# A change to a kernel

A Trainium2 kernel in raw Bass. Each change is traced through the code before it is run; then its result is given, and at the end why.

## The inputs

From the reference program:

~~~python
D_MODEL = 1024
BATCH = 1
SEQ = 512
DEPTH = 1
DEC_BATCH = 8
DEC_SEQ = 8
PAST_LEN = 2048
PAGE_SIZE = 128
HEAD_DIM = 64
MIX_WIDTH = D_MODEL
A_WIDTH = MIX_WIDTH // 2
B_WIDTH = MIX_WIDTH - A_WIDTH
A_HEADS = A_WIDTH // HEAD_DIM
B_HEADS = B_WIDTH // (2 * HEAD_DIM)
B_VDIM = 2 * HEAD_DIM
DILATIONS = ((128, 1), (512, 4), (2048, 16))
WINDOW_MAX = 2048
BAND_BLOCK = 128
D_FF = ((8 * D_MODEL // 3 + 127) // 128) * 128
ROPE_THETA = 10000.0
LN_EPS = 1e-5
RMS_EPS = 1e-5
DEEPNORM_ALPHA = (2.0 * DEPTH) ** 0.25
DEEPNORM_BETA = (8.0 * DEPTH) ** -0.25
FFN_RES = 0.5
N_ADA = 9
QKV_SPLITS = (A_WIDTH, 2 * A_WIDTH, 3 * A_WIDTH,
              3 * A_WIDTH + 2 * B_HEADS * HEAD_DIM,
              3 * A_WIDTH + 4 * B_HEADS * HEAD_DIM)
QKV_WIDTH = 3 * A_WIDTH + 4 * B_HEADS * HEAD_DIM + B_HEADS * B_VDIM
kernel_name = "hybrid_dilated_diff_attn_decoder_step"
_drawn_inputs = setup_inputs
def setup_inputs(seed: int = 0) -> dict:
    key = jax.random.key(seed)
    ks = jax.random.split(key, 24)
    f32 = jnp.float32
    n_pages = PAST_LEN // PAGE_SIZE
    n_pool = (DEC_BATCH * n_pages * 5) // 4
    w_buf = min(WINDOW_MAX, PAST_LEN)
    def nrm(k, shape, scale=1.0):
        return jax.random.normal(k, shape, f32) * scale
    perm = jax.random.permutation(ks[8], n_pool)
    page_table = perm[: DEC_BATCH * n_pages].reshape(DEC_BATCH, n_pages).astype(jnp.int32)
    return {
        "x_prompt": nrm(ks[0], (BATCH, SEQ, D_MODEL)),
        "x_sample": nrm(ks[1], (DEC_BATCH, DEC_SEQ, D_MODEL)),
        "c_prompt": nrm(ks[2], (BATCH, D_MODEL)),
        "c_sample": nrm(ks[3], (DEC_BATCH, D_MODEL)),
        "cache_win_k": nrm(ks[4], (DEPTH, DEC_BATCH, w_buf, A_HEADS, HEAD_DIM)),
        "cache_win_v": nrm(ks[5], (DEPTH, DEC_BATCH, w_buf, A_HEADS, HEAD_DIM)),
        "cache_diff_k": nrm(ks[6], (DEPTH, n_pool, PAGE_SIZE, B_HEADS, 2, HEAD_DIM)),
        "cache_diff_v": nrm(ks[7], (DEPTH, n_pool, PAGE_SIZE, B_HEADS, B_VDIM)),
        "page_table": page_table,
        "ln_g": 1.0 + nrm(ks[9], (DEPTH, 3, D_MODEL), 0.02),
        "ln_b": nrm(ks[10], (DEPTH, 3, D_MODEL), 0.02),
        "w_ada": nrm(ks[11], (DEPTH, D_MODEL, N_ADA * D_MODEL), D_MODEL ** -0.5),
        "b_ada": nrm(ks[12], (DEPTH, N_ADA * D_MODEL), 0.02),
        "ffn1_w_in": nrm(ks[13], (DEPTH, D_MODEL, 2 * D_FF), D_MODEL ** -0.5),
        "ffn1_w_out": nrm(ks[14], (DEPTH, D_FF, D_MODEL), DEEPNORM_BETA * D_FF ** -0.5),
        "ffn2_w_in": nrm(ks[15], (DEPTH, D_MODEL, 2 * D_FF), D_MODEL ** -0.5),
        "ffn2_w_out": nrm(ks[16], (DEPTH, D_FF, D_MODEL), DEEPNORM_BETA * D_FF ** -0.5),
        "w_qkv": nrm(ks[17], (DEPTH, D_MODEL, QKV_WIDTH), D_MODEL ** -0.5),
        "w_o": nrm(ks[18], (DEPTH, MIX_WIDTH, D_MODEL), DEEPNORM_BETA * MIX_WIDTH ** -0.5),
        "diff_lambda": nrm(ks[19], (DEPTH, 4, HEAD_DIM), 0.1),
        "subln_g": 1.0 + nrm(ks[20], (DEPTH, B_VDIM), 0.02),
    }
def setup_inputs(seed=0):
    import zlib
    import numpy as np
    out = dict(_drawn_inputs(seed))
    spreads = {}
    factors = {'diff_lambda': 3.619, 'subln_g': 29.619, 'cache_win_k': 3.828, 'cache_win_v': 3.541}
    for name, (base, spread) in spreads.items():
        noise = np.random.default_rng([zlib.crc32(name.encode()), seed]).standard_normal(out[name].shape)
        drawn = base * np.exp(spread * noise) if base else spread * noise
        out[name] = __import__('jax').numpy.asarray(drawn.astype(out[name].dtype))
    for name, factor in factors.items():
        out[name] = (out[name] * factor).astype(out[name].dtype)
    return out
~~~

## The kernel

This version passes the check below. Parts that the changes do not touch are left out, as marked.

~~~python
import math
from contextlib import ExitStack
import concourse.bass as bass
import numpy as np
from concourse import mybir
F32 = mybir.dt.float32
F32R = mybir.dt.float32r
I32 = mybir.dt.int32
ALU = mybir.AluOpType
ACT = mybir.ActivationFunctionType
AX_X = mybir.AxisListType.X
ds = bass.ds
P = 128
D = 1024
DB = D // P
NPR = 512
PT_ = NPR // P
NB = 8
NS = 8
NSM = NB * NS
T = NPR + NSM
# ... lines 22 to 26 left out
NC_ = 1 + NB
# ... lines 28 to 30 left out
QW = 512
E = 64
PAST = 2048
PAGE = 128
NPAGE = PAST // PAGE
# ... lines 36 to 40 left out
MASKED = -1e30
WCH = HB * P
# ... lines 43 to 48 left out
A_TILES = A_EVERY + A_REST
A_KEYS = A_TILES * P
A_CHUNKS = (3, 3, 2, 2)
B_CHUNKS = (4, 4, 4, 4)
KV_TILES = A_TILES + NPAGE
RING = KV_TILES // 2
NEWW = 2 * NSM - NS
def constants():
# ... lines 57 to 64 left out
    def log_count(delta):
# ... lines 66 to 68 left out
        return np.where(n > 0, np.log(np.maximum(n, 1)), MASKED).astype(np.float32)
    row, col = np.arange(P)[:, None], np.arange(NPR)[None, :]
    delta = row + (NPR - P) - col
    causal = np.where(delta >= 0, 0.0, MASKED).astype(np.float32)
    every = (np.arange(A_EVERY)[:, None] + STEP * np.arange(P)[None, :]).ravel()
    g, q = np.divmod(np.arange(P), REST_Q)
    rest = (PAST - DENSE + A_EVERY + np.arange(A_REST)[:, None] + (STEP * g + A_REST * q)[None, :]).ravel()
# ... lines 76 to 85 stand in the diff
    }
def build(nc, x_prompt, x_sample, c_prompt, c_sample, win_k, win_v, diff_k, diff_v, page_table, ln_g, ln_b,
          w_ada, b_ada, f1_in, f1_out, f2_in, f2_out, w_qkv, w_o, diff_lambda, subln_g,
          ident_d, rope_d, mask_a_d, mask_b_d, past_a_d, new_ab_d,
          y_prompt, y_sample, wkp, wvp, wks, wvs, dkp, dvp, dks, dvs):
    with ExitStack() as ctx:
        sems = {}
        def sem(name):
            if name not in sems:
                sems[name] = ctx.enter_context(nc.semaphore(name))
            return sems[name]
        at = [nc.sbuf_base + (-nc.sbuf_base) % 64]
        def place(name, shape, dt=F32, offset=None):
            size = int(np.prod(shape[1:])) * 4
            where = at[0] if offset is None else offset
            if offset is None:
                at[0] += (size + 63) // 64 * 64
            assert where + size <= nc.sbuf_usable_end, name
            return nc.alloc_sbuf_tensor_at(name, shape, dt, offset=where), where + (size + 63) // 64 * 64
        ident, _ = place("ident", [P, P])
# ... lines 106 to 109 left out
        stat, _ = place("stat", [P, 64])
# ... lines 111 to 121 left out
        wlo, treg = place("wlo", [P, 2, WCH], F32R)
# ... lines 123 to 145 left out
        QT, o = place("QT", [P, 8, T], offset=freg)
        KT, o = place("KT", [P, 8, T], offset=o)
        V, o = place("V", [P, 2, PT_ + 1, QW], offset=o)
        PTo = o
# ... lines 150 to 169 stand in the diff
        VH0, o = place("VH0", [P, PT_, P], offset=o)
        PP, o = place("PP", [P, 4, NPR], offset=o)
        QP, o = place("QP", [P, 2, 2, P], offset=o)
# ... lines 173 to 176 left out
        assert o <= treg
# ... lines 178 to 208 left out
        ps = ctx.enter_context(nc.psum_tensor("ps", [P, 8, 512], F32))
        block = ctx.enter_context(nc.Block())
        def pairs(eng, n, body, tail=0, head=1):
# ... lines 212 to 270 left out
        def fuse_affine(st):
            eng = nc.gpsimd
            a, b = modT[:, 3 * st + 1, :, :], modT[:, 3 * st, :, :]
            wide = lambda c: colT[:, c + (st - 1) * DB:c + st * DB].unsqueeze(2).to_broadcast([P, DB, NC_])
# ... lines 275 to 353 left out
        def first_pool():
            eng = nc.gpsimd
            eng.wait_ge(sem("cols"), 2)
            for half in range(2):
# ... lines 358 to 361 left out
                wide = lambda i: modT[:, i, ds_, 1:NC_].unsqueeze(3).to_broadcast([P, 4, NB, NS])
# ... lines 363 to 365 left out
        def modulate_vector(st):
# ... lines 367 to 369 left out
            for d in range(DB):
# ... lines 371 to 380 left out
                if d == 3:
                    eng.wait_ge(sem("step_shi"), st + 2)
                    upper, low = sample_parts(st)
# ... lines 384 to 486 left out
        def quarters_pool():
            eng = nc.gpsimd
            eng.wait_ge(sem("ada_used"), 2 * NM)
            split = lambda ap: ap.rearrange("p d (b s) -> p d b s", s=NS)
            for k in range(2):
                rows_ = slice(4 * k, 4 * k + 4)
                wide = lambda i: modT[:, i, rows_, 1:NC_].unsqueeze(3).to_broadcast([P, 4, NB, NS])
# ... lines 494 to 508 left out
        def modulate_pool_sums():
# ... lines 510 to 512 left out
            split = lambda ap: ap.rearrange("p d (b s) -> p d b s", s=NS)
            wide = lambda i: modT[:, i, :, 1:NC_].unsqueeze(3).to_broadcast([P, DB, NB, NS])
# ... lines 515 to 529 left out
        def modulate_pool(st):
# ... lines 531 to 534 left out
            wide = lambda i: modT[:, i, :, 1:NC_].unsqueeze(3).to_broadcast([P, DB, NB, NS])
# ... lines 536 to 546 left out
        def project_tensor(st, ph, xhi, xlo):
# ... lines 548 to 555 left out
            def variance(d):
                pe.wait_ge(sem("step_sq"), st * DB + d + 1)
                for j in range(4):
                    r, c = quarter(j)
                    m = pe.matmul(ps[r, 5, 0:TQ], one_d[:, 0:32], squares(st)[:, d, c], start=(d == 0), stop=(d == DB - 1),
                                  tile_position=(0, 32 * j))
                m.then_inc(sem("step_var"), 1)
            def mean_quarters(x, first):
                for j in range(4):
                    r, c = quarter(j)
                    m = pe.matmul(ps[r, 4, 0:TQ], one_d[:, 0:32], x[:, c], start=first, stop=not first,
                                  tile_position=(0, 32 * j), skip_group_check=True)
# ... lines 568 to 830 left out
        A11, S2, S3, S1, A12, S4, A22 = range(7)
# ... lines 832 to 1279 left out
        def first_products(i, half):
# ... lines 1281 to 1284 left out
            for k in range(DB):
                for j in range(4):
                    m = pe.matmul(ps[32 * j:32 * j + 32, 4 + i, half * P:(half + 1) * P], cT[:, k, :],
                                  w[:, k, j * P:(j + 1) * P], start=(k == 0), stop=(k == DB - 1),
                                  tile_position=(0, 32 * j))
# ... lines 1290 to 1320 left out
        def ada_products(i, kh):
# ... lines 1322 to 1326 left out
            for k in range(4 * kh, 4 * kh + 4):
                for j in range(4):
                    m = pe.matmul(ps[32 * j:32 * j + 32, 4 + i % 2, 0:256], cT[:, k, :],
                                  wada[n % 4][:, k % 4, j * 256:(j + 1) * 256], start=(k == 0), stop=(k == DB - 1),
                                  tile_position=(0, 32 * j))
# ... lines 1332 to 1563 left out
        def qkv_tensor():
# ... lines 1565 to 1567 left out
            for g in range(6):
                for c in range(4):
                    if 4 * g + c >= BY_SLICE:
# ... lines 1571 to 1574 left out
                        for t in range(PT_ + 1):
                            if c == 0 and 5 * g + t >= 6:
                                g0, t0 = divmod(5 * g + t - 6, 5)
# ... lines 1578 to 1626 left out
        def qkv_vector():
            eng = nc.vector
            both = tmp[0:NSM, 3, 0:QW]
# ... lines 1630 to 1637 left out
            def rotate(g, t):
# ... lines 1639 to 1643 left out
                if t == PT_:
                    add_samples(g, both).then_inc(sem("both"), 1)
                    eng.wait_ge(sem("both"), ROTS.index(g) + 1)
# ... lines 1647 to 1661 left out
                eng.tensor_tensor(o[:, :, 1, :], q(0)[:, :, 1, :], q(1)[:, :, 0, :], ALU.add).then_inc(sem("rot"), 1)
# ... lines 1663 to 1674 left out
            sample_v(5)
        QUARTERS = 8
        LAG = 5
# ... lines 1678 to 1687 stand in the diff
            return 16 * (b * (DMAS[0][c] + DMAS[1][c]) + DMAS[0][c] + m * DMAS[1][c])
        def first_tile(i):
            return sum(CH[k // 4][k % 4] for k in range(i))
        def ring_tile(i, k):
            return (first_tile(i) + k) % RING
        def freed_quarters(b, i):
# ... lines 1694 to 1696 left out
            run, tile = divmod(old, KV_TILES)
            return QUARTERS * run + max(k for k in range(QUARTERS) if first_tile(k) <= tile) + 1
        def positive(n):
            return not isinstance(n, int) or n > 0
        def back(b, i, lag):
            return (b, i - lag) if i >= lag else (b - 1, i - lag + QUARTERS)
        def alive(b):
            return not isinstance(b, int) or 0 <= b < NB
        def mixer_of(b, run):
            return run if not isinstance(b, int) else int(b >= 4)
# ... lines 1707 to 1720 left out
        def turn_of(pm, b, i):
            return QUARTERS * b + i if pm == 0 else 16 + 4 * b + i // 2
# ... lines 1723 to 1736 left out
        LAST = NB - 1
        VALUES_LAST = 1
        def attend_loads():
# ... lines 1740 to 1745 left out
            def load(b, i, is_v):
# ... lines 1747 to 1756 left out
                if last:
                    eng.wait_ge(sem("d_kt"), 4 * (QUARTERS * LAST + 6))
                    eng.wait_ge(sem("v_landed3"), landed_at(LAST, 0, 3))
                elif free and is_v:
                    eng.wait_ge(sem("d_pv"), free)
# ... lines 1762 to 1765 left out
                if m == 0:
                    r0 = ring_tile(i, 0)
# ... lines 1768 to 1771 left out
                    eng.dma_start(ring[:, r0:r0 + n, :], src).then_inc(s, 16)
# ... lines 1773 to 1778 left out
        def attend_sync(load):
            eng = nc.sync
            def body(b, run):
                for i in quarters(b):
# ... lines 1783 to 1785 left out
                    if b == NB and vi > 5:
                        vi = 13 - vi
                    if alive(vb) and (vb, vi) not in ((0, 0), (0, 1), (0, 2), (0, 3)):
                        load(vb, vi, 1)
            each_sequence(body)
        def attend_pool():
            eng = nc.gpsimd
            eng.memset(stat[:, 6:7], 0.0).then_inc(sem("d_zero"), 1)
# ... lines 1794 to 1800 stand in the diff
                for i in quarters(b):
                    if not alive(b):
                        continue
                    m, c = divmod(i, 4)
                    n = QUARTERS * b + i
                    if c == 0:
                        if positive(n - 4):
# ... lines 1808 to 1816 stand in the diff
                            eng.wait_ge(sem("p_score"), n - 2)
                        for h in range(2):
                            r = slice(h * E, (h + 1) * E)
                            eng.tensor_copy(QP[r, h, q % 2, :],
                                            QT[r, ds(b, 1), q * P:(q + 1) * P].rearrange("p a t -> p (a t)")).then_inc(sem("p_query"), 1)
                        eng.wait_ge(sem("p_query"), n + 2)
                    if pm == 1 and i == 6 or pm == 0 and i in (2, 6):
                        hd = head_of(pm, b, i)
                        if positive(heads_before(pm, b)):
# ... lines 1826 to 1835 left out
        def attend_tensor():
# ... lines 1837 to 1839 left out
            def turn_keys(b, i, f):
                m, c = divmod(i, 4)
                nt, kw = CH[m][c], P
# ... lines 1843 to 1845 left out
                if positive(2 * q + f // 2):
                    pe.wait_ge(sem("d_kcv" if f % 2 else "d_kca"), 2 * q + f // 2)
                for k in range(nt):
                    mm = pe.transpose(ps[:, f % 2, k * kw:(k + 1) * kw], k_ring[:, ring_tile(i, k), f * P:(f + 1) * P], ident[0:kw, 0:kw])
                mm.then_inc(sem("d_kt"), 1)
            def scores(b, i):
                m, c = divmod(i, 4)
# ... lines 1853 to 1870 stand in the diff
                m, c = divmod(i, 4)
                u = 2 * b + m
                if bank == 3 and not new and positive(prompt_turns):
                    pe.wait_ge(sem("p_copied"), prompt_turns)
                if c == 0 and not new:
                    pe.wait_ge(sem("d_exp"), u + 1)
# ... lines 1877 to 1890 stand in the diff
                mm.then_inc(sem("d_pt"), 1)
            def tile_of(b, i, k):
                if isinstance(b, int) and (b, i) == (LAST, 7):
                    return k_ring[:, VALUES_LAST + k, :]
                return v_ring[:, ring_tile(i, k), :]
            def values(b, i):
# ... lines 1897 to 1915 stand in the diff
            def prompt_scores(b, i):
                q = i // 2
                n, w = QUARTERS * b + i, (q + 1) * P
                pe.wait_ge(sem("p_query"), n + 2)
                if positive(n):
# ... lines 1921 to 1923 left out
                for h in range(2):
                    r = slice(h * E, (h + 1) * E)
                    pe.matmul(ps[:, 5 + h, 0:w], QP[r, h, q % 2, :], KT[r, ds(b, 1), 0:w].rearrange("p a t -> p (a t)"), start=True,
                              stop=True, tile_position=(h * E, 0)).then_inc(sem("p_score"), 1)
            def prompt_turn(b, i, pm, lb, li):
                h, q = step_of(pm, i)
                r = turn_of(pm, b, i)
                pe.wait_ge(sem("p_norm"), r + 1)
                if positive(r):
# ... lines 1933 to 1939 stand in the diff
                mm.then_inc(sem("p_turn"), 1)
            def prompt_values_both(b):
                pe.wait_ge(sem("p_copied"), QUARTERS * b + QUARTERS)
                pe.wait_ge(sem("p_values"), 2 * b + 2)
                if positive(2 * b):
                    pe.wait_ge(sem("p_out"), 2 * b)
                for kt in range(PT_):
                    for h, (w, x) in enumerate(((VH0, PTp0), (VH1, PTp1))):
                        mm = pe.matmul(ps[h * E:(h + 1) * E, 7, kt * P:NPR], w[:, kt, 0:E], x[:, kt, kt * P:NPR], start=(kt == 0),
                                       stop=(kt == PT_ - 1), tile_position=(0, h * E), skip_group_check=True)
                mm.then_inc(sem("p_pv"), 2)
            def prompt_values(b):
# ... lines 1952 to 1958 left out
                for kt in range(PT_):
                    mm = pe.matmul(ps[:, 7, kt * P:NPR], VH0[:, kt, :], PTp0[:, kt, kt * P:NPR], start=(kt == 0), stop=(kt == PT_ - 1),
                                   skip_group_check=True)
                mm.then_inc(sem("p_pv"), 1)
            def mean_head(squares_):
                for j in range(PT_):
                    mm = pe.matmul(ps[32 * j:32 * j + 32, 7, 0:P], one_v[:, 0:32], squares_[:, j * P:(j + 1) * P], start=True,
                                   stop=True, tile_position=(0, 32 * j))
                mm.then_inc(sem("r_mean"), 1)
            def spread_head(inverse):
                for j in range(PT_):
                    mm = pe.matmul(ps[:, 7, j * P:(j + 1) * P], sel[:, j, :], inverse[:, 0:P], start=True, stop=True)
                mm.then_inc(sem("r_mean"), 1)
            def body(b, run):
                for i in quarters(b):
                    lb, li = back(b, i, LAG)
                    if alive(b):
                        turn_keys(b, i, 0)
                        if isinstance(b, int) and b == 0 and i == 0:
                            wait_value(pe, 5, PT_ - 1)
                        turn_keys(b, i, 1)
                        if isinstance(b, int) and b == 0 and i == 0:
                            wait_value(pe, 5, PT_)
                    if i % 4 == 1 and alive(b - 1):
                        pe.wait_ge(sem("d_on"), 2 * (b - 1) + i // 4 + 1)
                        pe.transpose(ps[:, 4, P:2 * P], On[:], ident[:]).then_inc(sem("d_ot"), 1)
# ... lines 1985 to 1993 stand in the diff
                    if alive(b):
                        turn_keys(b, i, 2)
                        turn_keys(b, i, 3)
                    if alive(b) and i % 4 == 0:
                        scores_new(b, i)
                    if alive(tb) and is_turn(mixer_of(tb, run), ti):
                        prompt_turn(tb, ti, mixer_of(tb, run), lb, li)
                    if alive(lb):
                        values(lb, li)
                    if alive(b):
                        scores(b, i)
                    if ti == QUARTERS - 1 and alive(tb) and mixer_of(tb, run) == 0:
# ... lines 2006 to 2009 left out
                    if norm_head(b, i, run, 3):
                        pe.wait_ge(sem("r_sq"), b - 4)
                        mean_head(rms)
                    if norm_head(b, i, run, 6):
                        pe.wait_ge(sem("r_rs"), b - 4)
                        spread_head(rms)
            for b in range(NB):
                body(b, int(b >= 4))
# ... lines 2018 to 2035 stand in the diff
                    spread_head(rms_last)
                values(LAST, i)
            turn_out(1)
        def attend_scalar():
            eng = nc.scalar
            col = lambda k, i: stat[:, k + i % 4:k + i % 4 + 1]
            def evacuate(b, i, f):
# ... lines 2043 to 2047 left out
                eng.activation(KC[:, f, 0:w], ps[:, 0, 0:w], ACT.Copy).then_inc(sem("d_kca"), 1)
            def prompt_exp(b, i, pm):
                n, w = QUARTERS * b + i, (step_of(pm, i)[1] + 1) * P
                eng.wait_ge(sem("p_neg"), n + 1)
                eng.activation(PP[:, i % 4, 0:w], PP[:, i % 4, 0:w], ACT.Exp, bias=col(12, i), scale=1.0,
                               accum_out=col(16, i)).then_inc(sem("p_exp"), 1)
            def prompt_copy(b, i, pm):
                h, q = step_of(pm, i)
                eng.wait_ge(sem("p_turn"), turn_of(pm, b, i) + 1)
                free = heads_before(pm, b)
                if q == 0 and positive(free):
                    eng.wait_ge(sem("p_pv"), free)
                src = ps[:, 3, 0:(q + 1) * P].rearrange("p (k t) -> p k t", t=P)
                eng.activation(turned(pm, i)[:, 0:q + 1, q * P:(q + 1) * P], src, ACT.Copy).then_inc(sem("p_copied"), 1)
# ... lines 2062 to 2089 stand in the diff
                    if alive(b):
                        evacuate(b, i, 2)
                        prompt_exp(b, i, mixer_of(b, run))
                    if alive(tb) and is_turn(mixer_of(tb, run), ti):
                        prompt_copy(tb, ti, mixer_of(tb, run))
                    if i % 4 == 0 and alive(tb):
                        exp(tb, ti // 4)
                    if norm_head(b, i, run, 3):
                        eng.wait_ge(sem("p_out"), b + 4)
                        eng.activation(rms, QT[:, ds(b - 1, 1), 0:NPR].rearrange("p a t -> p (a t)"), ACT.Square).then_inc(sem("r_sq"), 1)
                    if norm_head(b, i, run, 4):
                        eng.wait_ge(sem("r_mean"), 2 * b - 9)
                        eng.activation(rms[:, 0:P], ps[:, 7, 0:P], ACT.Sqrt, bias=stat[:, 5:6], scale=1.0).then_inc(sem("r_std"), 1)
# ... lines 2103 to 2120 stand in the diff
            def evacuate(b, i, f):
                m, c = divmod(i, 4)
                w, q = chunk_keys(m, c), QUARTERS * b + i
                eng.wait_ge(sem("d_kt"), 4 * q + f + 1)
                if f == 1 and positive(q):
                    eng.wait_ge(sem("d_sc"), q)
                eng.tensor_copy(KC[:, f, 0:w], ps[:, 1, 0:w]).then_inc(sem("d_kcv"), 1)
            def prompt_top(b, i, pm):
# ... lines 2129 to 2133 left out
                eng.tensor_tensor_reduce(out=PP[:, i % 4, 0:w], in0=ps[:, 5 + i % 2, 0:w], in1=mask, scale=1.0, scalar=MASKED,
                                         op0=ALU.add, op1=ALU.max, accum_out=col(8, i)).then_inc(sem("p_max"), 1)
                eng.wait_ge(sem("p_max"), n + 1)
                eng.tensor_scalar(col(12, i), col(8, i), -1.0, None, ALU.mult).then_inc(sem("p_neg"), 1)
            def prompt_norm(b, i, pm):
# ... lines 2139 to 2141 left out
                eng.reciprocal(col(20, i), col(16, i)).then_inc(sem("p_rl"), 1)
# ... lines 2143 to 2146 left out
                elif h == 1:
                    eng.tensor_scalar(own, own, col(20, i), stat[:, 3:4], ALU.mult, ALU.mult).then_inc(sem("p_second"), 1)
                    eng.wait_ge(sem("p_second"), 4 * b - 16 + q + 1)
                    eng.scalar_tensor_tensor(out=first, in0=first, scalar=col(20, i - 1), in1=own,
                                             op0=ALU.mult, op1=ALU.add).then_inc(sem("p_norm"), 1)
            def prompt_out(b, pm):
# ... lines 2153 to 2172 stand in the diff
                        evacuate(b, i, 1)
                    if c == 1 and alive(b - 1):
                        eng.wait_ge(sem("d_ot"), u - 1)
                        turned_o = ps[:, 4, P:2 * P].rearrange("p (f x) -> p f x", f=4)
                        cols = ds(b * NS + NPR - NS, NS)
                        if m == 0:
                            for h in range(2):
                                r = slice(h * E, (h + 1) * E)
                                eng.tensor_copy(QT[r, 0:4, cols], turned_o[r, :, h * NS:(h + 1) * NS]).then_inc(sem("d_out"), 1)
                        else:
                            eng.tensor_scalar(part[:], turned_o[:, :, NS:2 * NS], stat[:, 3:4], None, ALU.mult).then_inc(sem("d_out"), 1)
                            eng.wait_ge(sem("d_out"), 2 * (u - 2) + 1)
                            eng.tensor_tensor(QT[:, 4:8, cols], part[:], turned_o[:, :, 0:NS], ALU.add).then_inc(sem("d_out"), 1)
                    if isinstance(b, int) and b == 4 and i == 0:
                        eng.wait_ge(sem("mask_landed"), 16)
                    if alive(b):
# ... lines 2189 to 2196 stand in the diff
                            eng.wait_ge(sem("d_snew"), u + 1)
                            if isinstance(b, int) and b == 0:
                                eng.wait_ge(sem("tables"), 4 * 16)
                            eng.tensor_tensor(S[m][:, o:o + NSM], ps[:, 5, 0:NSM], new_ab[:, m, NSM - NS - b * NS:2 * NSM - NS - b * NS],
                                              ALU.add).then_inc(sem("d_new"), 1)
# ... lines 2202 to 2223 stand in the diff
                    if norm_head(b, i, run, 7):
                        eng.wait_ge(sem("r_mean"), 2 * b - 8)
# ... lines 2226 to 2236 stand in the diff
            cols = slice(LAST * NS + NPR, LAST * NS + NPR + NS)
            def keep_first():
                eng.wait_ge(sem("d_ot"), 2 * LAST + 1)
                for h in range(2):
                    r = slice(h * E, (h + 1) * E)
                    eng.tensor_copy(QT[r, 0:4, cols], turned_o[r, :, h * NS:(h + 1) * NS]).then_inc(sem("d_out"), 1)
            def keep_second():
                eng.wait_ge(sem("d_ot"), 2 * LAST + 2)
                eng.tensor_scalar(part[:], turned_o[:, :, NS:2 * NS], stat[:, 3:4], None, ALU.mult).then_inc(sem("d_out"), 1)
                eng.wait_ge(sem("d_out"), 4 * LAST + 3)
                eng.tensor_tensor(QT[:, 4:8, cols], part[:], turned_o[:, :, 0:NS], ALU.add).then_inc(sem("d_out"), 1)
            def invert():
                eng.wait_ge(sem("r_std"), 4)
                eng.reciprocal(rms_last[:, 0:P], rms_last[:, 0:P]).then_inc(sem("r_rs"), 1)
            def lower(d):
                eng.wait_ge(sem("m_hhi"), d + 1)
                eng.tensor_tensor(hlo[:, d, :], QT[:, d, :], hhi[:, d, :].bitcast(F32), ALU.subtract).then_inc(sem("m_hlo"), 1)
# ... lines 2254 to 2261 stand in the diff
            lower(0)
            keep_second()
            lower(1)
# ... lines 2265 to 2268 left out
            head = QT[:, LAST, 0:NPR]
# ... lines 2270 to 2272 left out
            eng.reciprocal(tmp[:, 1, 0:4 * NSM], tmp[:, 1, 0:4 * NSM]).then_inc(sem("m_rms"), 1)
# ... lines 2274 to 2300 left out
            eng.wait_ge(sem("d_out"), 4 * LAST + 2)
            eng.wait_ge(sem("d_pv"), QUARTERS * LAST + 6)
# ... lines 2303 to 2307 left out
            eng.wait_ge(sem("d_out"), 4 * NB)
# ... lines 2309 to 2460 left out
~~~

## The check

Each version is built for the chip and then run in the instruction-level simulator with its race detector on. The run must end, and the outputs must be finite and agree with the reference within bounds. A version can fail by a data race, a semaphore race, a deadlock, NaN or inf, wrong values, a read of memory that it has not written, or a refusal by the build. The simulator fills memory that was never written with NaN and refuses most reads of bytes that still belong to an earlier tile. The race detector takes semaphore waits and drains, with what follows from them, as order. Queue order serves between TensorE's matmuls and transposes, except in the row-tile case below; on another engine it does not order a compute instruction's write after an earlier compute instruction's read, whatever the distance. It also counts as data races, when nothing orders them, two engines on one PSUM bank and 32-partition quadrant, reads included; two matmuls from different row tiles of one tiling mode into one bank and quadrant; and two Pool instructions in which different Q7 cores both read or both write the same 16 partitions, the cores being counted from each operand's start partition. A wait on an engine's compute instruction covers its earlier compute instructions. Most reads of SBUF or PSUM bytes last written under another tensor's name are refused, padding included.

## Change 1, to the kernel above

~~~diff
--- before.py
+++ after.py
@@ -76,10 +76,14 @@
     keys = np.concatenate([every, rest])
     query = (np.arange(P) % NS)[:, None]
     past = log_count(PAST + query - keys[None, :])
+    low = (np.arange(P) % 32 < 2 * NS)[:, None]
+    pieces = np.split(past, np.cumsum(np.array(A_CHUNKS) * P)[:-1], axis=1)
+    past = np.concatenate([np.where(low, pieces[0], pieces[1]), np.where(low, pieces[2], pieces[3])], axis=1)
     new = np.full((P, 2, NEWW), MASKED, np.float32)
     own = query - np.arange(NS)[None, :]
     new[:, 0, NSM - NS:NSM] = log_count(own)
     new[:, 1, NSM - NS:NSM] = np.where(own >= 0, 0.0, MASKED)
+    new[~low[:, 0]] = MASKED
     return {
         "ident": np.eye(P, dtype=np.float32), "rope": rope.reshape(P, -1),
         "mask_a": log_count(delta), "mask_b": causal, "past_a": past, "new_ab": new.reshape(P, -1),
@@ -150,20 +154,22 @@
         rot, o = place("rot", [P, PT_ + 1, QW], offset=o)
         rab, o = place("rab", [P, 2, QW], offset=o)
         PTd, o3 = place("PTd", [P, NPAGE + 1, P], offset=PTo)
-        S0, o3 = place("S0", [P, A_KEYS + NSM], offset=o3)
+        S0, o3 = place("S0", [P, A_KEYS // 2 + NSM], offset=o3)
         assert o3 <= o
         k_ring, o4 = place("k_ring", [P, RING, QW], offset=o)
         ropet, _ = place("ropet", [P, PT_ + 1, 2, E // 2], offset=o + (RING - 1) * QW * 4)
         pair, _ = place("pair", [P, DB, 2 * NSM], F32R, offset=o + (RING - 3) * QW * 4)
         mask_a, o = place("mask_a", [P, NPR], offset=o4)
-        past_a, o = place("past_a", [P, A_KEYS], offset=o)
+        past_a, o = place("past_a", [P, A_KEYS // 2], offset=o)
         v_ring, o = place("v_ring", [P, RING, QW], offset=hreg)
         KC, o = place("KC", [P, 4, QW], offset=o)
-        QB, o = place("QB", [P, 2, 4, 32], offset=o)
         On, o = place("On", [P, P], offset=o)
         part, o = place("part", [P, 4, NS], offset=o)
         assert o <= hend
-        S1, o = place("S1", [P, PAST + NSM], offset=treg)
+        S1, o = place("S1", [P, PAST // 2 + NSM], offset=treg)
+        fold_max, o = place("fold_max", [P, 4, 32], offset=o)
+        fold_sum, o = place("fold_sum", [P, 4, 32], offset=o)
+        QB, o = place("QB", [P, 2, 2, 4, 32], offset=o)
         assert o <= hreg
         S = (S0, S1)
         PTp0, o = place("PTp0", [P, PT_, NPR], offset=wreg[0])
@@ -1678,10 +1684,15 @@
         DRAIN = 6
         HEADS = 4 * 2 + 4
         CH = (A_CHUNKS, B_CHUNKS)
-        WID = (A_KEYS, PAST)
+        WID = (A_KEYS // 2, PAST // 2)
+        HR = 2 * NS
         DMAS = ((1, 1, 1, 1), (4, 4, 4, 4))
         def tile0(m, c):
             return sum(CH[m][:c])
+        def pair_tile(m, c):
+            return CH[m][0] if c >= 2 else 0
+        def turned_ahead(u, c):
+            return 3 * u + (2 if c >= 2 else 0)
         def chunk_keys(m, c):
             return CH[m][c] * P
         def landed_at(b, m, c):
@@ -1794,7 +1805,9 @@
             eng.wait_ge(qkv.used, qkv.chunks)
             eng.memset(QB[:], 0.0).then_inc(sem("d_zero"), 1)
             eng.memset(QP[:], 0.0).then_inc(sem("d_zero"), 1)
-            eng.wait_ge(sem("d_zero"), 3)
+            eng.memset(fold_max[:], 0.0).then_inc(sem("d_zero"), 1)
+            eng.memset(fold_sum[:], 0.0).then_inc(sem("d_zero"), 1)
+            eng.wait_ge(sem("d_zero"), 5)
             eng.wait_ge(sem("qk_copied"), 4 * (PT_ + 1))
             def body(b, run):
                 pm = mixer_of(b, run)
@@ -1808,9 +1821,10 @@
                             eng.wait_ge(sem("d_sc"), n - 4)
                         for h in range(2):
                             r = slice(h * E, (h + 1) * E)
-                            eng.tensor_copy(QB[r, m, :, h * NS:(h + 1) * NS],
-                                            QT[r, 4 * m:4 * m + 4, ds(b * NS + NPR, NS)]).then_inc(sem("d_qb"), 1)
-                        eng.wait_ge(sem("d_qb"), 4 * b + 2 * m + 2)
+                            for z in range(2):
+                                eng.tensor_copy(QB[r, m, z, :, HR * z + h * NS:HR * z + (h + 1) * NS],
+                                                QT[r, 4 * m:4 * m + 4, ds(b * NS + NPR, NS)]).then_inc(sem("d_qb"), 1)
+                        eng.wait_ge(sem("d_qb"), 8 * b + 4 * m + 4)
                     if i % 2 == 0:
                         q = i // 2
                         if positive(n - 2):
@@ -1853,18 +1867,18 @@
                 w, q = chunk_keys(m, c), QUARTERS * b + i
                 pe.wait_ge(sem("d_kca"), 2 * q + 2)
                 pe.wait_ge(sem("d_kcv"), 2 * q + 2)
-                if positive(q):
-                    pe.wait_ge(sem("d_smax"), q)
+                if c % 2 == 0 and positive(q // 2):
+                    pe.wait_ge(sem("d_smax"), q // 2)
                 for f in range(4):
-                    mm = pe.matmul(ps[32 * f:32 * f + 32, 2, 0:w], QB[:, m, f, :], KC[:, f, 0:w], start=True, stop=True,
-                                   tile_position=(0, 32 * f))
+                    mm = pe.matmul(ps[32 * f:32 * f + 32, 2, 0:w], QB[:, m, c % 2, f, :], KC[:, f, 0:w], start=(c % 2 == 0),
+                                   stop=(c % 2 == 1), tile_position=(0, 32 * f), skip_group_check=True)
                 mm.then_inc(sem("d_sc"), 1)
             def scores_new(b, i):
                 m = i // 4
-                pe.wait_ge(sem("d_qb"), 4 * b + 2 * m + 2)
+                pe.wait_ge(sem("d_qb"), 8 * b + 4 * m + 4)
                 pe.wait_ge(sem("p_max"), QUARTERS * b + i + 1)
                 for f in range(4):
-                    mm = pe.matmul(ps[32 * f:32 * f + 32, 5, 0:NSM], QB[:, m, f, :], KT[:, 4 * m + f, NPR:T], start=True, stop=True,
+                    mm = pe.matmul(ps[32 * f:32 * f + 32, 5, 0:NSM], QB[:, m, 0, f, :], KT[:, 4 * m + f, NPR:T], start=True, stop=True,
                                    tile_position=(0, 32 * f))
                 mm.then_inc(sem("d_snew"), 1)
             def turn_weights(b, i, new, bank=3, prompt_turns=0):
@@ -1877,14 +1891,12 @@
                 if bank != 3:
                     pe.wait_ge(sem("d_kca"), 2 * QUARTERS * NB)
                     pe.wait_ge(sem("d_kcv"), 2 * QUARTERS * NB)
-                elif isinstance(b, int) and (b, i) == (LAST, 7):
-                    pe.wait_ge(sem("d_ptc"), 5 * u + 1)
-                elif not new and positive(5 * u + c):
-                    pe.wait_ge(sem("d_ptc"), 5 * u + c + (c > 0))
+                elif not new and positive(turned_ahead(u, c)):
+                    pe.wait_ge(sem("d_ptc"), turned_ahead(u, c))
                 if new:
-                    mm = pe.transpose(ps[0:NSM, 2, 0:P], S[m][:, WID[m]:WID[m] + NSM], ident[:])
+                    mm = pe.transpose(ps[0:NSM, 4, 2 * P:3 * P], S[m][:, WID[m]:WID[m] + NSM], ident[:])
                 else:
-                    t0, kw = tile0(m, c), P
+                    t0, kw = pair_tile(m, c), P
                     for k in range(CH[m][c]):
                         o = (t0 + k) * P
                         mm = pe.transpose(ps[0:kw, bank, k * P:(k + 1) * P], S[m][:, o:o + kw], ident[:])
@@ -1897,19 +1909,20 @@
                 m, c = divmod(i, 4)
                 u = 2 * b + m
                 pe.wait_ge(sem(f"v_landed{c}"), landed_at(b, m, c))
-                pe.wait_ge(sem("d_ptc"), 5 * u + c + 2)
+                pe.wait_ge(sem("d_ptc"), 3 * u + (3 if c >= 2 else 2))
                 if c == 0 and positive(2 * u):
                     pe.wait_ge(sem("d_out"), 2 * u)
                 for k in range(CH[m][c]):
                     tile = tile0(m, c) + k
                     kw = P
                     for f in range(4):
-                        mm = pe.matmul(ps[32 * f:32 * f + 32, 4, 0:P], PTd[0:kw, tile, 32 * f:32 * f + 32],
+                        r0 = 32 * f + HR * (c % 2)
+                        mm = pe.matmul(ps[32 * f:32 * f + HR, 4, 0:P], PTd[0:kw, pair_tile(m, c) + k, r0:r0 + HR],
                                        tile_of(b, i, k)[:, f * P:(f + 1) * P], start=(tile == 0), stop=(tile == sum(CH[m]) - 1),
                                        tile_position=(0, 32 * f), skip_group_check=True)
                     if tile == 0:
                         for f in range(4):
-                            pe.matmul(ps[32 * f:32 * f + 32, 4, 0:P], PTd[0:NSM, NPAGE, 32 * f:32 * f + 32],
+                            pe.matmul(ps[32 * f:32 * f + HR, 4, 0:P], PTd[0:NSM, NPAGE, 32 * f:32 * f + HR],
                                       V[0:NSM, m, PT_, f * P:(f + 1) * P], start=False, stop=False,
                                       tile_position=(0, 32 * f), skip_group_check=True)
                 mm.then_inc(sem("d_pv"), 1)
@@ -1933,7 +1946,7 @@
                     pe.wait_ge(sem("p_copied"), r)
                 if alive(lb):
                     m, c = divmod(li, 4)
-                    pe.wait_ge(sem("d_ptc"), 5 * (2 * lb + m) + c + (c > 0) + 1)
+                    pe.wait_ge(sem("d_ptc"), turned_ahead(2 * lb + m, c) + 1)
                 src = (i - pm) % 4
                 for kt in range(q + 1):
                     mm = pe.transpose(ps[:, 3, kt * P:(kt + 1) * P], PP[:, src, kt * P:(kt + 1) * P], ident[:])
@@ -1985,9 +1998,7 @@
                     if alive(b) and i % 2 == 0:
                         prompt_scores(b, i)
                     tb, ti = back(b, i, 1)
-                    if alive(lb):
-                        if li % 4 == 0 and alive(b):
-                            pe.wait_ge(sem("d_smax"), QUARTERS * b + i)
+                    if alive(lb) and li % 2 == 0:
                         turn_weights(lb, li, False, prompt_turns=turn_of(mixer_of(tb, run), tb, ti))
                         if li % 4 == 0:
                             turn_weights(lb, li, True)
@@ -2018,18 +2029,15 @@
             def turn_out(m):
                 pe.wait_ge(sem("d_on"), 2 * LAST + m + 1)
                 pe.transpose(ps[:, 4, P:2 * P], On[:], ident[:]).then_inc(sem("d_ot"), 1)
-            turn_weights(LAST, 3, False, prompt_turns=turn_of(1, LAST, 7))
             prompt_turn(LAST, 7, 1, LAST, 3)
             values(LAST, 3)
             prompt_values(LAST)
             turn_out(0)
             turn_weights(LAST, 4, False, prompt_turns=turn_of(1, LAST, 7) + 1)
             turn_weights(LAST, 4, True)
-            turn_weights(LAST, 5, False, 0)
-            turn_weights(LAST, 6, False, 1)
+            turn_weights(LAST, 6, False, 0)
             pe.wait_ge(sem("r_sq"), 4)
             mean_head(rms_last)
-            turn_weights(LAST, 7, False)
             for i in range(4, 8):
                 if i == 7:
                     pe.wait_ge(sem("r_rs"), 4)
@@ -2062,28 +2070,28 @@
             def copy_weights(b, i, new, bank=3):
                 m, c = divmod(i, 4)
                 u = 2 * b + m
-                g = 1 if new else c + (c > 0)
-                eng.wait_ge(sem("d_pt"), 5 * u + g + 1)
-                if positive(4 * u + c - 3) and not new:
-                    eng.wait_ge(sem("d_pv"), 4 * u + c - 3)
+                g = 1 if new else turned_ahead(0, c)
+                eng.wait_ge(sem("d_pt"), 3 * u + g + 1)
+                if positive(4 * u + c - 2) and not new:
+                    eng.wait_ge(sem("d_pv"), 4 * u + c - 2)
                 if new:
-                    eng.activation(PTd[0:NSM, NPAGE, :], ps[0:NSM, 2, 0:P], ACT.Copy).then_inc(sem("d_ptc"), 1)
+                    eng.activation(PTd[0:NSM, NPAGE, :], ps[0:NSM, 4, 2 * P:3 * P], ACT.Copy).then_inc(sem("d_ptc"), 1)
                 else:
-                    t0, nt, kw = tile0(m, c), CH[m][c], P
+                    t0, nt, kw = pair_tile(m, c), CH[m][c], P
                     eng.activation(PTd[0:kw, t0:t0 + nt, :], ps[0:kw, bank, 0:nt * P].rearrange("p (t r) -> p t r", r=P),
                                    ACT.Copy).then_inc(sem("d_ptc"), 1)
             def exp(b, m):
                 w = WID[m] + NSM
                 eng.wait_ge(sem("d_neg"), 2 * b + m + 1)
                 eng.activation(S[m][:, 0:w], S[m][:, 0:w], ACT.Exp, bias=stat[:, 41:42], scale=1.0,
-                               accum_out=stat[:, 42:43]).then_inc(sem("d_exp"), 1)
+                               accum_out=fold_sum[:, 0, 0:1]).then_inc(sem("d_exp"), 1)
             def body(b, run):
                 for i in quarters(b):
                     lb, li = back(b, i, LAG)
                     tb, ti = back(b, i, 1)
                     if alive(b):
                         evacuate(b, i, 0)
-                    if alive(lb):
+                    if alive(lb) and li % 2 == 0:
                         copy_weights(lb, li, False)
                     if alive(lb) and li % 4 == 0:
                         copy_weights(lb, li, True)
@@ -2103,18 +2111,15 @@
             for g in (1, 4):
                 eng.wait_ge(sem(f"kept{g}"), 16 * (PT_ + 1))
             over_sequences(eng, body)
-            copy_weights(LAST, 3, False)
             prompt_copy(LAST, 7, 1)
             exp(LAST, 1)
             eng.wait_ge(sem("p_out"), HEADS)
             eng.activation(rms_last, QT[:, LAST, 0:NPR], ACT.Square).then_inc(sem("r_sq"), 1)
             copy_weights(LAST, 4, False)
             copy_weights(LAST, 4, True)
-            copy_weights(LAST, 5, False, 0)
-            copy_weights(LAST, 6, False, 1)
+            copy_weights(LAST, 6, False, 0)
             eng.wait_ge(sem("r_mean"), 7)
             eng.activation(rms_last[:, 0:P], ps[:, 7, 0:P], ACT.Sqrt, bias=stat[:, 5:6], scale=1.0).then_inc(sem("r_std"), 1)
-            copy_weights(LAST, 7, False)
         def attend_vector():
             eng = nc.vector
             col = lambda k, i: stat[:, k + i % 4:k + i % 4 + 1]
@@ -2153,20 +2158,43 @@
                 n = 1 if pm else 2
                 eng.wait_ge(sem("p_pv"), heads_before(pm, b) + n)
                 eng.tensor_copy(QT[:, ds(b, 1), 0:NPR].rearrange("p a t -> p (a t)"), ps[:, 7, :]).then_inc(sem("p_out"), n)
+            both = lambda ap: ap.rearrange("p (a c) -> p a c", a=2)
+            wide = lambda ap: ap.unsqueeze(1).to_broadcast([P, 2, HR])
             def top(b, i):
                 m, c = divmod(i, 4)
-                w, o = chunk_keys(m, c), tile0(m, c) * P
+                w, o = chunk_keys(m, c), pair_tile(m, c) * P
                 bias = past_a[:, o:o + w] if m == 0 else stat[:, 6:7].to_broadcast([P, w])
                 eng.wait_ge(sem("d_sc"), QUARTERS * b + i + 1)
                 eng.tensor_tensor_reduce(out=S[m][:, o:o + w], in0=ps[:, 2, 0:w], in1=bias, scale=1.0, scalar=MASKED,
-                                         op0=ALU.add, op1=ALU.max, accum_out=stat[:, 32 + c:33 + c]).then_inc(sem("d_smax"), 1)
+                                         op0=ALU.add, op1=ALU.max, accum_out=stat[:, 32 + c // 2:33 + c // 2]).then_inc(sem("d_smax"), 1)
+            def invert_sum(u, m):
+                eng.wait_ge(sem("d_exp"), u + 1)
+                eng.transpose(fold_sum[:, 1, :], fold_sum[:, 0, :]).then_inc(sem("d_rl"), 1)
+                eng.wait_ge(sem("d_rl"), 4 * u + 1)
+                eng.tensor_tensor(both(fold_sum[:, 2, :]), wide(fold_sum[:, 1, 0:HR]), wide(fold_sum[:, 1, HR:32]),
+                                  ALU.add).then_inc(sem("d_rl"), 1)
+                eng.wait_ge(sem("d_rl"), 4 * u + 2)
+                eng.transpose(fold_sum[:, 3, :], fold_sum[:, 2, :]).then_inc(sem("d_rl"), 1)
+                eng.wait_ge(sem("d_rl"), 4 * u + 3)
+                eng.reciprocal(stat[:, 43 + m:44 + m], fold_sum[:, 3, 0:1]).then_inc(sem("d_rl"), 1)
+            def negate_top(u):
+                eng.reduce_max(fold_max[:, 0, 0:1], stat[:, 32:35], AX_X).then_inc(sem("d_mall"), 1)
+                eng.wait_ge(sem("d_mall"), 4 * u + 1)
+                eng.transpose(fold_max[:, 1, :], fold_max[:, 0, :]).then_inc(sem("d_mall"), 1)
+                eng.wait_ge(sem("d_mall"), 4 * u + 2)
+                eng.tensor_tensor(both(fold_max[:, 2, :]), wide(fold_max[:, 1, 0:HR]), wide(fold_max[:, 1, HR:32]),
+                                  ALU.max).then_inc(sem("d_mall"), 1)
+                eng.wait_ge(sem("d_mall"), 4 * u + 3)
+                eng.transpose(fold_max[:, 3, :], fold_max[:, 2, :]).then_inc(sem("d_mall"), 1)
+                eng.wait_ge(sem("d_mall"), 4 * u + 4)
+                eng.tensor_scalar(stat[:, 41:42], fold_max[:, 3, 0:1], -1.0, None, ALU.mult).then_inc(sem("d_neg"), 1)
             def body(b, run):
                 for i in quarters(b):
                     m, c = divmod(i, 4)
                     u = 2 * b + m
                     o = WID[m]
                     if c == 1 and alive(b - 1):
-                        eng.wait_ge(sem("d_rl"), u - 1)
+                        eng.wait_ge(sem("d_rl"), 4 * (u - 1))
                         eng.wait_ge(sem("d_pv"), 4 * (u - 2) + 4)
                         eng.tensor_scalar(On[:], ps[:, 4, 0:P], stat[:, 43 + m:44 + m], None, ALU.mult).then_inc(sem("d_on"), 1)
                     if alive(b):
@@ -2189,8 +2217,7 @@
                         prompt_top(b, i, mixer_of(b, run))
                     pb, pi = back(b, i, 2)
                     if c == 1 and alive(pb):
-                        eng.wait_ge(sem("d_exp"), u)
-                        eng.reciprocal(stat[:, 44 - m:45 - m], stat[:, 42:43]).then_inc(sem("d_rl"), 1)
+                        invert_sum(u - 1, 1 - m)
                     if alive(b):
                         evacuate(b, i, 3)
                         if c == 0:
@@ -2202,22 +2229,20 @@
                         prompt_norm(b, i, mixer_of(b, run))
                         if c == 1:
                             eng.wait_ge(sem("d_new"), u + 1)
-                            eng.reduce_max(stat[:, 36:37], S[m][:, o:o + NSM], AX_X).then_inc(sem("d_mnew"), 1)
+                            eng.reduce_max(stat[:, 34:35], S[m][:, o:o + NSM], AX_X).then_inc(sem("d_mnew"), 1)
                     for pm, lag in ((0, 2), (1, 3)):
                         hb, hi_ = back(b, i, lag)
                         if hi_ == QUARTERS - 1 and alive(hb) and mixer_of(hb, run) == pm:
                             prompt_out(hb, pm)
-                    if alive(b):
+                    if alive(b) and c % 2 == 1:
                         top(b, i)
                     if alive(b) and c == 3:
-                        eng.wait_ge(sem("d_smax"), QUARTERS * b + i + 1)
+                        eng.wait_ge(sem("d_smax"), 2 * u + 2)
                         eng.wait_ge(sem("d_mnew"), u + 1)
                         if positive(u):
                             eng.wait_ge(sem("d_neg"), u)
-                            eng.wait_ge(sem("d_rl"), u)
-                        eng.reduce_max(stat[:, 40:41], stat[:, 32:37], AX_X).then_inc(sem("d_mall"), 1)
-                        eng.wait_ge(sem("d_mall"), u + 1)
-                        eng.tensor_scalar(stat[:, 41:42], stat[:, 40:41], -1.0, None, ALU.mult).then_inc(sem("d_neg"), 1)
+                            eng.wait_ge(sem("d_rl"), 4 * u)
+                        negate_top(u)
                     if norm_head(b, i, run, 5):
                         eng.wait_ge(sem("r_std"), b - 4)
                         eng.reciprocal(rms[:, 0:P], rms[:, 0:P]).then_inc(sem("r_rs"), 1)
@@ -2226,11 +2251,11 @@
                         head = QT[:, ds(b - 1, 1), 0:NPR].rearrange("p a t -> p (a t)")
                         eng.scalar_tensor_tensor(out=head, in0=head, scalar=stat[:, 4:5], in1=ps[:, 7, :],
                                                  op0=ALU.mult, op1=ALU.mult).then_inc(sem("r_rms"), 1)
-            eng.wait_ge(sem("d_zero"), 3)
+            eng.wait_ge(sem("d_zero"), 5)
             for b in range(NB):
                 body(b, int(b >= 4))
             def weigh_out(m):
-                eng.wait_ge(sem("d_rl"), 2 * LAST + m + 1)
+                eng.wait_ge(sem("d_rl"), 4 * (2 * LAST + m + 1))
                 eng.wait_ge(sem("d_pv"), 4 * (2 * LAST + m) + 4)
                 eng.tensor_scalar(On[:], ps[:, 4, 0:P], stat[:, 43 + m:44 + m], None, ALU.mult).then_inc(sem("d_on"), 1)
             turned_o = ps[:, 4, P:2 * P].rearrange("p (f x) -> p f x", f=4)
@@ -2254,8 +2279,7 @@
             weigh_out(0)
             prompt_out(LAST, 1)
             keep_first()
-            eng.wait_ge(sem("d_exp"), 2 * NB)
-            eng.reciprocal(stat[:, 44:45], stat[:, 42:43]).then_inc(sem("d_rl"), 1)
+            invert_sum(2 * LAST + 1, 1)
             invert()
             split_lo(wo, 0, 0)
             weigh_out(1)
~~~

### Trace

1. Hunks in order.
- constants: past_a folds chunk pairs onto rows (low = p%32<16); new_ab is masked on high rows.
- place: S0, S1, past_a halve; fold_max, fold_sum [P,4,32] are new; QB becomes [P,2,2,4,32] and moves behind S1 in treg.
- WID halves; HR=16; pair_tile, turned_ahead are new.
- Pool: two memsets, d_zero 5; four QB copies, d_qb 8b+4m+4.
- scores: accumulates chunk pairs in bank 2; d_smax q//2.
- turn_weights, values, prompt_turn: d_ptc counts 3 per unit; new transpose goes to ps[0:64,4,256:384]; values writes 16 rows per quadrant.
- Bodies and tails: turns and copies on even li only.
- copy_weights: d_pt 3u+g+1, d_pv 4u+c-2, reads bank 4. exp accumulates into fold_sum.
- Vector: top on odd c, invert_sum, negate_top, d_rl and d_mall count 4 per unit.

2. Shapes. A_CHUNKS (3,3,2,2): pairs are 384 and 256 wide, 640 = 1280/2. B: 512+512 = 1024. pair_tile is 3 or 4 for c>=2; widths within a pair match. past_a_d is declared in lines left out. treg shrinks: S1 loses 4096 B, additions are 512+512+2048 B.

3. Scores. z=0 fills QB columns 0:16, z=1 columns 16:32, the rest stays zero from the memset. c even starts with `start=True` per quadrant f; c odd adds into the same columns. The Trainium skill, "PSUM — Partial Sum Buffer", states that first_mm clears bits only for the bank and the quadrants written. Nothing else writes bank 2 now, so the pair sums correctly. d_smax rises once per odd c: q=2 waits 1, q=4 waits 2, q=62 waits 31. Each equals the tops issued so far.

4. QB reuse. Pool waits d_sc >= n-4 at c==0: for n=8 that is scores 0..3, the last readers of QB[m=0]. scores_new(0,0) precedes them on TensorE. Ordered by that wait.

5. Turn counts. Per unit u: c=0 gives d_pt 3u+1, new 3u+2, c=2 3u+3. copy_weights waits 3u+1, 3u+2, 3u+3; d_ptc follows the same numbering. values c<2 waits 3u+2, c>=2 waits 3u+3. Turn c=2 waits d_ptc 3u+2, covering bank 3's c=0 copy. prompt_turn with c odd waits 3u+1 or 3u+3, already issued on ScalarE. PTd overwrite: c=0 waits d_pv 4u-2, values(u-1,c=1), the readers of tiles below pair_tile of that unit. For u odd (B after A), c=0 writes tiles 0..3, while A's c=2,3 read tiles 3..4. Is tile 3 overwritten early? copy c=0 waits d_pt 3u+1, a TensorE transpose issued after values(u-1,c=3) of the previous iteration; a wait on an engine's compute instruction covers its earlier compute instructions. That wait closes it.

6. Bank 4 is the new hazard. Users: values writes 0:128, the On transpose writes 128:256, VectorE reads both, the new transpose writes 256:384 on quadrants 0,1, and ScalarE reads it. The new turn runs at li%4==0, so i = li+5 gives i%4==1, the same iteration as the On transpose. Take (b=1,i=1): lb=0, li=4, u=1. TensorE order: wait d_on >= 1, `pe.transpose(ps[:, 4, P:2 * P], On[:]...)` incrementing d_ot to 1, prompt_scores skipped (i odd), turn_weights(0,4,False), turn_weights(0,4,True).

7. What does VectorE do then? At c==1: `eng.wait_ge(sem("d_ot"), u - 1)` with its u=2, then tensor_copy from `turned_o` = ps[:,4,128:256], rows 0:64 and 64:128, raising d_out. The new transpose writes ps[0:64,4,256:384], same bank, quadrants 0 and 1. Its waits: for new=True the p_copied branch, the d_exp branch and the d_ptc branch all require `not new`; bank==3 by default, so the d_kca branch is skipped. The preceding non-new turn waits p_copied turn_of(tb,ti)=turn_of(0,1,0)=8, d_exp 2, d_ptc 3. Do these follow VectorE's reads? p_copied 8 is prompt_copy of (0,7), done in iteration (1,0). d_exp 2 is exp(0,1), issued at (1,0). d_ptc 3 is the copy at li=2. All come from earlier iterations, before d_ot=1. TensorE's wait on d_out exists only in values (`c == 0 ... d_out, 2 * u`), issued later. So TensorE's write and VectorE's read on bank 4, quadrants 0-1, are unordered. The same skill page states that different columns of one bank and quadrant still collide, and the check counts it.

8. ScalarE too: copy_weights(new) reads ps[0:64,4,256:384] after d_pt 3u+2 only; VectorE's turned_o reads follow d_ot only. Two readers on one bank and quadrant, with no semaphore chain between them. This is a second instance.

9. First trip: the new turn for u=0 falls at (0,5), where alive(b-1) is false; no On traffic, so no conflict. u=1 at (1,1) is the first clash. Before that, does anything fail earlier? values(0,0) waits d_ptc 2, after ScalarE's bank-4 read. `On` reads ps[:,4,0:P] on all 128 partitions while values now writes only rows 32f..32f+16. Rows 16..31 of bank 4 columns 0:128 were written earlier by first_products and ada_products under the name ps, so they are finite and initialised; the transpose moves them to columns of turned_o 16..31, which are never read. No NaN arises there.

10. Values. Chunks c odd use PTd columns from r0 = 32f+16, summed into the same 16 output rows; the folded max and sum make this right. In fold: transpose of a 32x32 block puts column 0 into row 32k; max of halves, broadcast, transposed back gives column 0 per partition. The other columns are memset zeros. The exp write to fold_sum[:,0,0] follows d_neg, which follows d_rl 4u; VectorE waits d_zero 5. fold reuse is ordered by d_neg >= u and d_rl >= 4u. stat[:,32:35] holds two tops and the new maximum; high rows carry -1e30 there, harmless under max.

11. The start flag: the On transpose and new transpose both precede values c=0, whose `start=(tile == 0)` opens the group, so bits are not cleared mid-group. In the tail turn_out(0) precedes turn_weights(LAST,4,True), with keep_first reading bank 4 unordered again; bank 0 turn waits d_kca. Counts reveal no deadlock: invert_sum(u-1) waits d_exp u, as before.

12. Ranking. Counts, shapes and arithmetic hold. The bank-4 conflict of steps 7 and 8 rests on printed waits and is missing order on every schedule, first at iteration (1,1). A build refusal of the 16-row outputs or the VectorE transposes is not shown by any rule: outputs start at 32f, matching tile_position. The forecast is a data race on PSUM bank 4.

Verdict before the run: it fails with a data race (chance of passing: 7 in 100).

### Result

The version failed with a data race.

~~~text
PsumBankConflict: PSUM bank conflict (core 0): DVE READ(ps) and the earlier PE WRITE(ps) both use PSUM bank 4, partitions 0-31, and nothing orders them: the earlier instruction is PE instruction #4498 and engine DVE is only synchronized with PE instructions through #4493.
Prior Instruction I-15439 :  PE Matmult out=[dt.float32@ps_set+2304:[[4096, 64], [1, 128]]] in=[dt.float32@ident_49_set:[[128, 128], [1, 128]], dt.float32@S1_97_set+1024:[[1088, 128], [1, 64]]] start_tensor_calc=True stop_tensor_calc=True is_transpose=True tile_size=(128, 64) tile_position=(0, 0)  update:S[d_pt]++1
Current Instruction I-7684 : DVE TensorCopy wait:S[d_ot]>=1 out=[dt.float32@QT_81_set+512:[[4608, 64], [576, 4], [1, 8]]] in=[dt.float32@ps_set+2176:[[4096, 64], [32, 4], [1, 8]]]  update:S[d_out]++1
~~~

## Trying a fix

Step 7 of the trace found this. The message's PE Matmult is the `new` transpose into bank 4, byte 2304, raising `d_pt`; DVE's TensorCopy of `turned_o` at byte 2176 waits only for `d_ot` >= 1. The transpose needs a wait for `d_out` 2u, which also orders step 8's ScalarE read.

~~~diff
--- before.py
+++ after.py
@@ -1895,4 +1895,6 @@
                     pe.wait_ge(sem("d_ptc"), turned_ahead(u, c))
                 if new:
+                    if positive(2 * u):
+                        pe.wait_ge(sem("d_out"), 2 * u)
                     mm = pe.transpose(ps[0:NSM, 4, 2 * P:3 * P], S[m][:, WID[m]:WID[m] + NSM], ident[:])
                 else:
~~~

At (1,1) u is 1 and VectorE has raised `d_out` to 2 after both copies; at (1,5) it reaches 4. In the tail `keep_first` brings 30 for u = 15, and it needs only `turn_out(0)` and earlier work, so no cycle shows. ScalarE reads after `d_pt`, and `values` waits for its copy. The remaining risk is a second fault in left-out lines, such as a later use of the moved memory or an old semaphore count. Chance of passing: 77 in 100.

The patched version passed the check.

The run confirms that `d_out` at 2u orders the pair and that the added wait makes no cycle; the patched version was not run on a chip. It cures the fault: the wait that `values` already makes for `d_out` at 2u before its first chunk now also stands before the new transpose. It keeps the whole change, but TensorE's instructions between the two places, the key turns 2 and 3 and the prompt turn among them, now also come after VectorE's `turned_o` reads, which the fault did not require. "at byte 2176" and "byte 2304" are false: both are float32 element offsets, 4·512+128 and 4·512+256.

## Why change 1 failed

The deciding rule is in the Trainium skill, "PSUM — Partial Sum Buffer": two engines on one bank and quadrant collide even on disjoint columns. That page says the chip raises PSUM_COLLISION and colliding reads mostly return wrong data, so a chip is harmed whenever the two overlap (not run). Before the change the transpose wrote bank 2, and where it met live scores the `d_smax` wait ordered it after VectorE's reads there.

The trace in hindsight. Step 7 decided it, and the run bears it out. Step 2 (`past_a_d`) and step 9 (the columns that `first_products` and `ada_products` cover before the `On` read) rested partly on left-out lines. The result settles step 12's doubt: the build accepts the 16-row outputs and the VectorE transposes. ScalarE's bank-4 read in step 8 and the tail clash with `keep_first` in step 11 were not reported; in the patched version the same wait orders both, since the copy follows the transpose through `d_pt` and the tail's wait is for 30.

To carry over. When a PSUM output moves into free columns of a bank already in use, list every other engine's access to that bank and quadrant, in the same iteration and in neighbouring ones, and find an order made by semaphores between the moved accesses and each of them, in either direction; disjoint columns give no protection.
